# Hand-ordered issue of the Strassen-Winograd FFN: pair products, operand preparation and the down projection under a manual schedule

A Trainium2 kernel in Tile, reviewed for correctness before it was run.

## The reference

~~~python
import jax, jax.numpy as jnp
from jax import lax
import numpy as np
D_MODEL = 1024
BATCH = 1
SEQ = 1024
DEPTH = 1
N_META = 16
HEAD_DIM = 64
MIX_WIDTH = D_MODEL
W_A = MIX_WIDTH // 2
W_B = MIX_WIDTH - W_A
N_HEADS_A = W_A // HEAD_DIM
N_HEADS_B = W_B // HEAD_DIM
CONV_A_WIDTH = 3
CONV_B_WIDTH = 31
IN_PROJ_WIDTH = 3 * W_A + 2 * W_B
D_FF = ((8 * D_MODEL // 3 + 255) // 256) * 256
RMS_EPS = 1e-6
LN_EPS = 1e-5
kernel_name = "hybrid_shortconv_conformer_block"
def rms_norm(x, g):
    xf = x.astype(jnp.float32)
    y = xf * lax.rsqrt(jnp.mean(xf * xf, axis=-1, keepdims=True) + RMS_EPS)
    return (y * g.astype(jnp.float32)).astype(x.dtype)
def layer_norm(x, g, b):
    xf = x.astype(jnp.float32)
    mu = jnp.mean(xf, axis=-1, keepdims=True)
    var = jnp.mean(jnp.square(xf - mu), axis=-1, keepdims=True)
    y = (xf - mu) * lax.rsqrt(var + LN_EPS)
    return (y * g.astype(jnp.float32) + b.astype(jnp.float32)).astype(x.dtype)
def causal_depthwise_conv(u, w):
    k = w.shape[0]
    return lax.conv_general_dilated(
        u, w[:, None, :].astype(u.dtype),
        window_strides=(1,), padding=[(k - 1, 0)],
        dimension_numbers=("NWC", "WIO", "NWC"),
        feature_group_count=u.shape[-1])
def mixer(xn, w_in, conv_a_w, conv_b_w, conv_b_bias, ln_b_gain, ln_b_bias, w_out):
    h = jnp.einsum("btd,de->bte", xn, w_in)
    b_gate, c_gate, h_a, glu_val, glu_gate = jnp.split(
        h, [W_A, 2 * W_A, 3 * W_A, 3 * W_A + W_B], axis=-1)
    y_a = b_gate * causal_depthwise_conv(c_gate * h_a, conv_a_w)
    g = glu_val * jax.nn.sigmoid(glu_gate)
    z = causal_depthwise_conv(g, conv_b_w) + conv_b_bias.astype(g.dtype)
    y_b = jax.nn.silu(layer_norm(z, ln_b_gain, ln_b_bias))
    y = jnp.concatenate([y_a, y_b], axis=-1)
    return jnp.einsum("bte,ed->btd", y, w_out)
def swiglu(xn, w_gate, w_up, w_down):
    a = jnp.einsum("btd,df->btf", xn, w_gate)
    u = jnp.einsum("btd,df->btf", xn, w_up)
    return jnp.einsum("btf,fd->btd", jax.nn.silu(a) * u, w_down)
def setup_inputs(seed: int = 0) -> dict:
    key = jax.random.key(seed)
    ks = jax.random.split(key, 20)
    f32 = jnp.float32
    def nrm(k, shape, scale):
        return jax.random.normal(k, shape, f32) * scale
    def gain(k, n):
        return jnp.ones((DEPTH, n), f32) + 0.05 * jax.random.normal(k, (DEPTH, n), f32)
    return {
        "x": jax.random.normal(ks[0], (BATCH, SEQ, D_MODEL), f32),
        "meta_tokens": nrm(ks[1], (N_META, D_MODEL), 1.0),
        "pre_mix_norm": gain(ks[2], D_MODEL),
        "w_in": nrm(ks[3], (DEPTH, D_MODEL, IN_PROJ_WIDTH), D_MODEL ** -0.5),
        "conv_a_w": nrm(ks[4], (DEPTH, CONV_A_WIDTH, W_A), CONV_A_WIDTH ** -0.5),
        "conv_b_w": nrm(ks[5], (DEPTH, CONV_B_WIDTH, W_B), CONV_B_WIDTH ** -0.5),
        "conv_b_bias": nrm(ks[6], (DEPTH, W_B), 0.02),
        "ln_b_gain": gain(ks[7], W_B),
        "ln_b_bias": nrm(ks[8], (DEPTH, W_B), 0.02),
        "w_out": nrm(ks[9], (DEPTH, MIX_WIDTH, D_MODEL), MIX_WIDTH ** -0.5),
        "post_mix_norm": gain(ks[10], D_MODEL),
        "pre_ffn_norm": gain(ks[11], D_MODEL),
        "w_gate": nrm(ks[12], (DEPTH, D_MODEL, D_FF), D_MODEL ** -0.5),
        "w_up": nrm(ks[13], (DEPTH, D_MODEL, D_FF), D_MODEL ** -0.5),
        "w_down": nrm(ks[14], (DEPTH, D_FF, D_MODEL), D_FF ** -0.5),
        "post_ffn_norm": gain(ks[15], D_MODEL),
    }
def reference(x, meta_tokens, pre_mix_norm, w_in, conv_a_w, conv_b_w, conv_b_bias,
              ln_b_gain, ln_b_bias, w_out, post_mix_norm, pre_ffn_norm,
              w_gate, w_up, w_down, post_ffn_norm):
    b = x.shape[0]
    meta = jnp.broadcast_to(meta_tokens[None].astype(x.dtype), (b, N_META, x.shape[-1]))
    h = jnp.concatenate([meta, x], axis=1)
    for l in range(DEPTH):
        mix = mixer(rms_norm(h, pre_mix_norm[l]), w_in[l], conv_a_w[l], conv_b_w[l],
                    conv_b_bias[l], ln_b_gain[l], ln_b_bias[l], w_out[l])
        h = h + rms_norm(mix, post_mix_norm[l])
        ff = swiglu(rms_norm(h, pre_ffn_norm[l]), w_gate[l], w_up[l], w_down[l])
        h = h + rms_norm(ff, post_ffn_norm[l])
    return h[:, N_META:, :]
_drawn_inputs = setup_inputs
def setup_inputs(seed=0):
    import zlib
    import numpy as np
    out = dict(_drawn_inputs(seed))
    spreads = {}
    factors = {'conv_b_bias': 3.372, 'ln_b_bias': 6.503}
    for name, (base, spread) in spreads.items():
        noise = np.random.default_rng([zlib.crc32(name.encode()), seed]).standard_normal(out[name].shape)
        drawn = base * np.exp(spread * noise) if base else spread * noise
        out[name] = __import__('jax').numpy.asarray(drawn.astype(out[name].dtype))
    for name, factor in factors.items():
        out[name] = (out[name] * factor).astype(out[name].dtype)
    return out
~~~

## The kernel before

This version passed the check below.

~~~python
from contextlib import ExitStack
import concourse.bass as bass
import concourse.tile as tile
from concourse import mybir
from concourse.masks import make_identity
from concourse._compat import with_exitstack
F32 = mybir.dt.float32
F32R = mybir.dt.float32r
I32 = mybir.dt.int32
AF = mybir.ActivationFunctionType
ALU = mybir.AluOpType
PSUM = bass.MemoryType.PSUM
P = 128
D = 1024
SEQ = 1024
META = 16
PAD = 4
TT = PAD + META + SEQ
T3 = TT // 3
CA = 3
CB = 31
TC = SEQ + CA - 1
C3 = TC // 3
G0 = CB - 1 - META - PAD
DFF = 2816
KD = D // P
NF = DFF // P
NP = NF // 2
HALF = SEQ // 2
RMS_EPS = 1e-6
LN_EPS = 1e-5
MAGIC = 1597463007.0
RSCALE = -1.0 / 8192.0
LOW = 2000
HEAD = (1, 6, 7, 7)
O_MIX = 0
O_CA = O_MIX + KD
O_CB = O_CA + 4 * CA
O_CBB = O_CB + 4 * CB
O_LG = O_CBB + 4
O_LB = O_LG + 4
NPAR = O_LB + 4
@with_exitstack
def hybrid_block(ctx: ExitStack, tc: tile.TileContext, xT, x, w_in, w_out, w_gate, w_up, w_down, par, g_post, g_ffn, g_out, out):
    nc = tc.nc
    const = ctx.enter_context(tc.tile_pool(name="const", bufs=1))
    dram = ctx.enter_context(tc.tile_pool(name="dram", bufs=1, space=bass.MemoryType.DRAM))
    wp = ctx.enter_context(tc.tile_pool(name="wp", bufs=3))
    xg = ctx.enter_context(tc.tile_pool(name="xg", bufs=8))
    sm = ctx.enter_context(tc.tile_pool(name="sm", bufs=2))
    tp = ctx.enter_context(tc.tile_pool(name="tp", bufs=5))
    pa = ExitStack()
    aux = pa.enter_context(tc.tile_pool(name="aux", bufs=2, space=PSUM))
    ident = const.tile([P, P], F32, name="ident")
    make_identity(nc, ident)
    pw = aux.tile([P, 512], F32, tag="a", name="warm")
    for i in range(12):
        nc.tensor.matmul(pw[:, :P], ident, ident, start=True, stop=True)
    ones = const.tile([P, P], F32, name="ones")
    nc.vector.memset(ones, 1.0 / 512.0)
    pr = const.tile([P, NPAR], F32, name="pr")
    def big(name, dt=F32R, pool=None):
        return (pool or xg).tile([P, 2 * TT if pool is None else 4 * HALF], dt, tag="x", name=name)
    def blocks(t):
        return t[:, : 4 * HALF].rearrange("p (a b) -> p a b", a=4)
    def load_unit(src, name):
        ws = wp.tile([P, D], F32, tag="ws", name=f"ws_{name}", bufs=3)
        nc.sync.dma_start(ws, src)
        return ws
    def split_unit(ws, name, eng=None):
        wh = wp.tile([P, D], F32R, tag="wh", name=f"wh_{name}")
        wl = wp.tile([P, D], F32R, tag="wl", name=f"wl_{name}")
        nc.scalar.copy(wh, ws)
        (eng or nc.gpsimd).tensor_tensor(wl, ws, wh.bitcast(F32), op=ALU.subtract)
        return wh, wl
    def unit(src, name, eng=None):
        return split_unit(load_unit(src, name), name, eng)
    def mm3(o, lh, ll, rh, rl, start, stop, again=False):
        nc.tensor.matmul(o, lh, rh, start=start, stop=False, skip_group_check=again)
        nc.tensor.matmul(o, lh, rl, start=False, stop=False, skip_group_check=again)
        nc.tensor.matmul(o, ll, rh, start=False, stop=stop, skip_group_check=again)
    def rsqrt_n(ss, inv_n, eps, n, name, more=None):
        v = sm.tile([P, 16], F32, tag="v", name=f"v_{name}")
        b = sm.tile([P, 16], I32, tag="b", name=f"b_{name}")
        s = sm.tile([P, 16], F32, tag="s", name=f"s_{name}")
        t = sm.tile([P, 16], F32, tag="tt", name=f"t_{name}")
        v, b, s, t = v[:, :n], b[:, :n], s[:, :n], t[:, :n]
        nc.vector.tensor_scalar(v, ss, inv_n, eps, op0=ALU.mult, op1=ALU.add)
        if more is not None:
            nc.vector.tensor_scalar(v, more, inv_n, v, op0=ALU.mult, op1=ALU.add)
        nc.vector.tensor_scalar(b, v.bitcast(I32), 1, None, op0=ALU.logical_shift_right)
        nc.vector.tensor_scalar(s.bitcast(I32), b, -1.0, MAGIC, op0=ALU.mult, op1=ALU.add)
        for k in (3.0, 12.0, 768.0):
            if n == 1:
                nc.vector.tensor_scalar(t, s, v, s, op0=ALU.mult, op1=ALU.mult)
            else:
                nc.vector.tensor_tensor(t, s, s, op=ALU.mult)
                nc.vector.tensor_tensor(t, t, v, op=ALU.mult)
            nc.vector.scalar_tensor_tensor(s, t, k, s, op0=ALU.subtract, op1=ALU.mult)
        return s
    p1 = ExitStack()
    ya = ExitStack()
    yap = ya.enter_context(tc.tile_pool(name="yap", bufs=8, side="right"))
    gp = p1.enter_context(tc.tile_pool(name="gp", bufs=4))
    ct = p1.enter_context(tc.tile_pool(name="ct", bufs=2))
    ps1 = p1.enter_context(tc.tile_pool(name="ps1", bufs=2, space=PSUM))
    def units_in(m):
        return w_in[m]
    M_B, M_C, M_H, M_V, M_G = 0, 4, 8, 12, 16
    nc.scalar.dma_start(pr, par)
    xhb = [big(f"xh{j}").rearrange("p (a b) -> p a b", a=2) for j in range(4)]
    xlb = [big(f"xl{j}").rearrange("p (a b) -> p a b", a=2) for j in range(4)]
    for t in xhb + xlb:
        nc.gpsimd.memset(t[:, :, :PAD].bitcast(F32), 0.0)
    xh = [xhb[k // 2][:, k % 2, :] for k in range(KD)]
    xl = [xlb[k // 2][:, k % 2, :] for k in range(KD)]
    def load_x(k):
        t = tp.tile([P, TT], F32, tag="t", name=f"xs{k}")[:, PAD:]
        nc.sync.dma_start(t, xT[k])
        return t
    w0 = {}
    for n in ("g0", "v0"):
        w0[n] = [wp.tile([P, D], dt, tag=tag, name=f"{tag}_in_{n}", bufs=3) for dt, tag in ((F32, "ws"), (F32R, "wh"), (F32R, "wl"))]
    def load_w0(n, m, c):
        nc.sync.dma_start(w0[n][0][:, c], units_in(m)[:, c])
    def split_w0(n, c):
        ws, wh, wl = w0[n]
        nc.scalar.copy(wh[:, c], ws[:, c])
        nc.vector.tensor_tensor(wl[:, c], ws[:, c], wh[:, c].bitcast(F32), op=ALU.subtract)
    sa = [gp.tile([P, G0 + TT], F32, tag="g", name=f"sa{j}")[:, G0 + PAD :] for j in range(2)]
    def split_x(k):
        h, l, t = xh[k][:, PAD:], xl[k][:, PAD:], xs[k]
        g = pr[:, O_MIX + k : O_MIX + k + 1]
        nc.scalar.activation(h, t, AF.Copy, scale=g)
        nc.vector.scalar_tensor_tensor(l, t, g, h.bitcast(F32), op0=ALU.mult, op1=ALU.subtract)
    def square_x(k):
        t = xs[k]
        if k < 2:
            nc.scalar.activation(sa[k], t, AF.Square)
        else:
            nc.scalar.activation(t, t, AF.Square)
            j = int(k in (3, 5))
            (nc.vector, nc.gpsimd)[j].tensor_tensor(sa[j], sa[j], t, op=ALU.add)
    xs = {}
    cut = [slice(0, 2 * P), slice(2 * P, D)]
    for j in range(2):
        load_w0("g0", M_G, cut[j])
        xs[j] = load_x(j)
        load_w0("v0", M_V, cut[j])
    for k in range(2, KD):
        xs[k] = load_x(k)
    for j in range(2):
        split_w0("g0", cut[j])
        split_x(j)
        split_w0("v0", cut[j])
    for k in range(KD):
        if k >= 2:
            split_x(k)
        square_x(k)
    wg0, wv0 = w0["g0"][1:], w0["v0"][1:]
    pg0 = ps1.tile([P, 3, 512], F32, tag="p", name="p_g0")
    pv0 = ps1.tile([P, 3, 512], F32, tag="p", name="p_v0")
    def mm_k(p, w, k, t0, n, parts):
        ks = slice(k * P, (k + 1) * P)
        for j in range(parts):
            ts_ = slice(t0 + j * n, t0 + (j + 1) * n)
            mm3(p[:, j, :n], w[0][:, ks], w[1][:, ks], xh[k][:, ts_], xl[k][:, ts_], k == 0, k == KD - 1)
    for k in range(KD):
        mm_k(pg0, wg0, k, 0, T3, 3)
        mm_k(pv0, wv0, k, 0, T3, 3)
    NT = SEQ // P
    ss = aux.tile([P, 512], F32, tag="a", name="ss_x")
    nc.vector.tensor_tensor(sa[0], sa[0], sa[1], op=ALU.add)
    for i in range(NT + 1):
        c = slice(META + i * P, META + (i + 1) * P) if i < NT else slice(0, META)
        nc.tensor.matmul(ss[: c.stop - c.start, i : i + 1], sa[0][:, c], ones[:, :1], start=True, stop=True)
    sx = sm.tile([P, 16], F32, tag="sx", name="sx")
    nc.gpsimd.memset(sx, 1.0)
    nc.vector.tensor_copy(sx[:, :NT], ss[:, :NT])
    nc.vector.tensor_copy(sx[:META, NT : NT + 1], ss[:META, NT : NT + 1])
    rx = rsqrt_n(sx[:, : NT + 1], 512.0 / D, RMS_EPS, NT + 1, "x")
    rB = gp.tile([P, TT], F32, tag="rB", name="rB", bufs=1)
    nc.gpsimd.memset(rB[:, :PAD], 0.0)
    for i0, i1 in ((NT, NT + 1), (0, 4), (4, 8)):
        pb = aux.tile([P, 512], F32, tag="a", name=f"pb_x{i0}")
        for i in range(i0, i1):
            n = P if i < NT else META
            nc.tensor.transpose(pb[:, (i - i0) * P : (i - i0) * P + n], rx[:n, i : i + 1].broadcast_to([n, P]), ident[:n, :n])
        n = META if i0 == NT else 512
        o = PAD if i0 == NT else PAD + META + i0 * P
        nc.scalar.activation(rB[:, o : o + n], pb[:, :n], AF.Copy, scale=RSCALE)
    r2 = gp.tile([P, TT], F32, tag="r2", name="r2", bufs=1)
    nc.gpsimd.tensor_tensor(r2, rB, rB, op=ALU.mult)
    rB3 = rB.rearrange("p (a b) -> p a b", a=3)
    gpad = []
    def glu(a, pgt, pvt, first):
        sg = tp.tile([P, TT], F32, tag="t", name=f"sg{a}")
        sg3 = sg.rearrange("p (a b) -> p a b", a=3)
        if first:
            nc.scalar.copy(sg3, pgt[:, :, :T3])
            vs = tp.tile([P, TT], F32, tag="t", name=f"vs{a}")
            nc.scalar.copy(vs.rearrange("p (a b) -> p a b", a=3), pvt()[:, :, :T3])
            nc.vector.tensor_tensor(sg, sg, rB, op=ALU.mult)
        else:
            nc.vector.tensor_tensor(sg3, pgt[:, :, :T3], rB3, op=ALU.mult)
        nc.scalar.activation(sg, sg, AF.Sigmoid)
        nc.gpsimd.tensor_tensor(sg, sg, rB, op=ALU.mult)
        gt = gp.tile([P, G0 + TT], F32, tag="g", name=f"g{a}")
        nc.gpsimd.memset(gt[:, :G0], 0.0)
        if first:
            nc.vector.tensor_tensor(gt[:, G0:], vs, sg, op=ALU.mult)
        else:
            nc.vector.tensor_tensor(gt[:, G0:].rearrange("p (a b) -> p a b", a=3), pvt()[:, :, :T3], sg3, op=ALU.mult)
        gpad.append(gt)
    z = [gp.tile([P, SEQ], F32, tag="z", name=f"z{a}") for a in range(4)]
    wb = lambda a, j: pr[:, O_CB + a * CB + j : O_CB + a * CB + j + 1]
    def conv_head(a):
        nc.scalar.activation(z[a], gpad[a][:, 0:SEQ], AF.Identity, scale=wb(a, 0), bias=pr[:, O_CBB + a : O_CBB + a + 1])
        for j in range(1, HEAD[a]):
            t = ct.tile([P, SEQ], F32, tag="ct", name=f"ct{a}{j}")
            nc.scalar.activation(t, gpad[a][:, j : j + SEQ], AF.Copy, scale=wb(a, j))
            nc.gpsimd.tensor_tensor(z[a], z[a], t, op=ALU.add)
    def conv_tail(pieces, psum=True):
        if psum:
            acc = [aux.tile([P, 512], F32, tag="a", name=f"acc{a}{hf}") for a, hf in pieces]
        else:
            acc = [z[a][:, hf * HALF : (hf + 1) * HALF] for a, hf in pieces]
        first = min(HEAD[a] for a, hf in pieces)
        for j in range(first, CB):
            for (a, hf), p in zip(pieces, acc):
                if j < HEAD[a]:
                    continue
                o = z[a][:, hf * HALF : (hf + 1) * HALF]
                s = gpad[a][:, hf * HALF + j : hf * HALF + j + HALF]
                nc.vector.scalar_tensor_tensor(o if j == CB - 1 else p, s, wb(a, j), o if j == HEAD[a] else p, op0=ALU.mult, op1=ALU.add)
    yh, yl = [None] * 8, [None] * 8
    yb = {}
    def chunk_sum(t, src):
        nc.vector.tensor_tensor(t, src(0), src(1), op=ALU.add)
        nc.vector.tensor_tensor(t, t, src(2), op=ALU.add)
        nc.vector.tensor_tensor(t, t, src(3), op=ALU.add)
        return t
    def spread(col, name):
        pb = aux.tile([P, 512], F32, tag="a", name=f"pb_{name}")
        for i in range(4):
            nc.tensor.transpose(pb[:, i * P : (i + 1) * P], col[:, i : i + 1].broadcast_to([P, P]), ident)
        return pb
    def layer_norm(hf):
        hs = slice(hf * HALF, (hf + 1) * HALF)
        zs = chunk_sum(ct.tile([P, SEQ], F32, tag="ct", name=f"zs{hf}")[:, :HALF], lambda a: z[a][:, hs])
        pm = aux.tile([P, 512], F32, tag="a", name=f"pm{hf}")
        nc.tensor.matmul(pm, ones, zs, start=True, stop=True)
        sq = [ct.tile([P, SEQ], F32, tag="ct", name=f"sq{hf}{i}") for i in range(2)]
        for a in range(4):
            nc.vector.tensor_tensor(z[a][:, hs], z[a][:, hs], pm, op=ALU.subtract)
            nc.scalar.activation(sq[a // 2][:, (a % 2) * HALF : (a % 2 + 1) * HALF], z[a][:, hs], AF.Square)
        vs = chunk_sum(sq[0][:, :HALF], lambda a: sq[a // 2][:, (a % 2) * HALF : (a % 2 + 1) * HALF])
        pst = aux.tile([P, 512], F32, tag="a", name=f"pst{hf}")
        for i in range(4):
            nc.tensor.matmul(pst[:, i : i + 1], vs[:, i * P : (i + 1) * P], ones[:, :1], start=True, stop=True)
        var = sm.tile([P, 16], F32, tag="var", name=f"var{hf}")
        nc.vector.tensor_copy(var[:, :4], pst[:, :4])
        r = rsqrt_n(var[:, :4], 1.0, LN_EPS, 4, f"ln{hf}")
        pv = spread(r, f"r{hf}")
        for a in range(4):
            if yh[4 + a] is None:
                if a % 2 == 0:
                    for j in "hl":
                        yb[j] = big(f"yb{j}{a}")[:, : 2 * SEQ].rearrange("p (a b) -> p a b", a=2)
                yh[4 + a] = yb["h"][:, a % 2, :]
                yl[4 + a] = yb["l"][:, a % 2, :]
            zz = z[a][:, hs]
            nc.vector.scalar_tensor_tensor(zz, zz, RSCALE, pv, op0=ALU.mult, op1=ALU.mult)
            nc.scalar.activation(zz, zz, AF.Silu, scale=pr[:, O_LG + a : O_LG + a + 1], bias=pr[:, O_LB + a : O_LB + a + 1])
            nc.scalar.copy(yh[4 + a][:, hs], zz)
            nc.vector.tensor_tensor(yl[4 + a][:, hs], zz, yh[4 + a][:, hs].bitcast(F32), op=ALU.subtract)
    def later():
        return tc.high_priority(offset=-LOW)
    glu(0, pg0, lambda: pv0, True)
    with later():
        conv_head(0)
    def proj(m, name, t0, n, parts):
        w = unit(units_in(m), name)
        p = ps1.tile([P, 3, 512], F32, tag="p", name=f"p_{name}")
        for k in range(KD):
            mm_k(p, w, k, t0, n, parts)
        return p
    def background(a):
        with later():
            conv_head(a)
            if a == 1:
                conv_tail([(0, 0), (0, 1)])
            elif a == 2:
                conv_tail([(1, 0), (2, 0)])
            elif a == 3:
                conv_tail([(3, 0), (1, 1)])
    for a in range(1, 4):
        pgt = proj(M_G + a, f"in_g{a}", 0, T3, 3)
        glu(a, pgt, lambda: proj(M_V + a, f"in_v{a}", 0, T3, 3), False)
        background(a)
    T0 = PAD + META
    rC = r2[:, T0 - CA + 1 :]
    rS = rB[:, T0:]
    for a in range(4):
        pc = proj(M_C + a, f"in_c{a}", T0 - CA + 1, C3, 3)
        cs = tp.tile([P, TT], F32, tag="t", name=f"cs{a}")[:, :TC]
        cs3 = cs.rearrange("p (a b) -> p a b", a=3)
        nc.scalar.copy(cs3, pc[:, :, :C3])
        nc.gpsimd.tensor_tensor(cs, cs, rC, op=ALU.mult)
        ph = proj(M_H + a, f"in_h{a}", T0 - CA + 1, C3, 3)
        nc.vector.tensor_tensor(cs3, ph[:, :, :C3], cs3, op=ALU.mult)
        wa = lambda j: pr[:, O_CA + a * CA + j : O_CA + a * CA + j + 1]
        cv = tp.tile([P, TT], F32, tag="t", name=f"cv{a}")[:, :SEQ]
        nc.scalar.activation(cv, cs[:, 0:SEQ], AF.Copy, scale=wa(0))
        for j in range(1, CA):
            u = tp.tile([P, TT], F32, tag="t", name=f"u{a}{j}")[:, :SEQ]
            nc.scalar.activation(u, cs[:, j : j + SEQ], AF.Copy, scale=wa(j))
            nc.gpsimd.tensor_tensor(cv, cv, u, op=ALU.add)
        nc.gpsimd.tensor_tensor(cv, cv, rS, op=ALU.mult)
        pb = proj(M_B + a, f"in_b{a}", T0, HALF, 2)
        cv2 = cv.rearrange("p (a b) -> p a b", a=2)
        nc.vector.tensor_tensor(cv2, pb[:, 0:2, :], cv2, op=ALU.mult)
        h = yap.tile([P, SEQ], F32R, tag="y", name=f"yh{a}")
        l = yap.tile([P, SEQ], F32R, tag="y", name=f"yl{a}")
        nc.scalar.copy(h, cv)
        nc.vector.tensor_tensor(l, cv, h.bitcast(F32), op=ALU.subtract)
        yh[a], yl[a] = h, l
        if a == 1:
            layer_norm(0)
            with later():
                conv_tail([(2, 1), (3, 1)], psum=False)
    gB = {}
    for name, src in (("post", g_post), ("ffn", g_ffn)):
        t = tp.tile([P, TT], F32, tag="t", name=f"gB_{name}")[:, :D]
        nc.scalar.dma_start(t, src.broadcast_to([P, D]))
        nc.scalar.mul(t, t, RSCALE)
        gB[name] = t
    layer_norm(1)
    p1.close()
    bp = ctx.enter_context(tc.tile_pool(name="bp", bufs=2))
    p2 = ExitStack()
    hp = p2.enter_context(tc.tile_pool(name="hp", bufs=4))
    ps2 = pa.enter_context(tc.tile_pool(name="ps2", bufs=6, space=PSUM))
    jp = ya.enter_context(tc.tile_pool(name="jp", bufs=2))
    hd = [dram.tile([P, D], F32, tag=f"hd{i}", name=f"hd{i}") for i in range(KD)]
    def leave_psum(i, p):
        jk = jp.tile([P, D], F32, tag="jk", name=f"jk{i}")
        s1 = sm.tile([P, 16], F32, tag="s1", name=f"s1_{i}", bufs=3)
        for q in range(2):
            d = slice(q * 512, (q + 1) * 512)
            sq = jp.tile([P, 512], F32, tag="sq", name=f"sq{i}{q}")
            nc.scalar.activation(sq, p[q], AF.Square, accum_out=s1[:, q : q + 1])
            nc.vector.tensor_tensor(jk[:, d], p[q], gB["post"][:, d], op=ALU.mult)
        return jk, s1
    def post_mix(i, jk, s1):
        h = hp.tile([P, D], F32, tag="h", name=f"h{i}")
        nc.sync.dma_start(h, x[i * P : (i + 1) * P, :])
        r1 = rsqrt_n(s1[:, 0:1], 1.0 / D, RMS_EPS, 1, f"pm{i}", s1[:, 1:2])
        nc.vector.scalar_tensor_tensor(h, jk, r1, h, op0=ALU.mult, op1=ALU.add)
        nc.sync.dma_start(hd[i], h)
        return h
    raw = {}
    def ffn_norm(i, h):
        n = tp.tile([P, TT], F32, tag="t", name=f"hn{i}")[:, :D]
        s2 = sm.tile([P, 16], F32, tag="s2", name=f"s2_{i}")
        nc.scalar.activation(n, h, AF.Square, accum_out=s2[:, 0:1])
        r2 = rsqrt_n(s2[:, 0:1], 1.0 / D, RMS_EPS, 1, f"pf{i}")
        nc.vector.scalar_tensor_tensor(n, h, r2, gB["ffn"], op0=ALU.mult, op1=ALU.mult)
        c = slice((i % 4) * P, (i % 4 + 1) * P)
        for q in range(2):
            pt = aux.tile([P, 512], F32, tag="a", name=f"pt{i}_{q}")
            for k in range(4):
                nc.tensor.transpose(pt[:, k * P : (k + 1) * P], n[:, (4 * q + k) * P : (4 * q + k + 1) * P], ident)
            p4 = pt.rearrange("p (a b) -> p a b", a=4)
            nc.scalar.copy(raw[q, i // 4][:, :, c], p4)
            if (q, i // 4) == (0, 0):
                nc.vector.tensor_copy(B11[0][:, :, c], p4)
                nc.vector.tensor_tensor(B11[1][:, :, c], p4, B11[0][:, :, c].bitcast(F32), op=ALU.subtract)
    B11 = [blocks(big(f"B11{j}", pool=bp)) for j in "hl"]
    for q, t in ((0, 0), (1, 1), (0, 1), (1, 0)):
        raw[q, t] = blocks(big(f"raw{q}{t}", F32))
    for grp in ((0, 1, 2), (3, 4, 5), (6, 7)):
        pm = {i: [ps2.tile([P, 512], F32, tag="p", name=f"po{i}{q}") for q in range(2)] for i in grp}
        for k in range(KD):
            w = unit(w_out[k], f"o{grp[0]}_{k}")
            for i in grp:
                c = slice(i * P, (i + 1) * P)
                for q in range(2):
                    d = slice(q * 512, (q + 1) * 512)
                    mm3(pm[i][q], yh[k][:, c], yl[k][:, c], w[0][:, d], w[1][:, d], k == 0, k == KD - 1)
        left = {i: leave_psum(i, pm[i]) for i in grp}
        for i in grp:
            ffn_norm(i, post_mix(i, *left[i]))
    ya.close()
    p2.close()
    pa.close()
    rp = ctx.enter_context(tc.tile_pool(name="rp", bufs=5, side="right", reuse_waits="tile"))
    st = ctx.enter_context(tc.tile_pool(name="st", bufs=13, reuse_waits="tile"))
    psf = ctx.enter_context(tc.tile_pool(name="psf", bufs=8, space=PSUM, reuse_waits="tile"))
    def bank(name):
        return psf.tile([P, 512], F32, tag="p", name=name)
    def piece(name):
        return st.tile([P, 512], F32, tag="s", name=name)
    def add(o, a, b, eng=None):
        (eng or nc.vector).tensor_tensor(o, a, b, op=ALU.add)
    def sub(o, a, b, eng=None):
        (eng or nc.vector).tensor_tensor(o, a, b, op=ALU.subtract)
    def mul(o, a, b, eng=None):
        (eng or nc.vector).tensor_tensor(o, a, b, op=ALU.mult)
    n_ops = [0]
    def operand(src, name):
        t = wp.tile([P, 2, 512], F32R, tag=("wh", "wl")[n_ops[0] % 2], name=f"op_{name}")
        n_ops[0] += 1
        nc.scalar.copy(t[:, 0, :], src)
        sub(t[:, 1, :], src, t[:, 0, :].bitcast(F32))
        return t
    def split_big(src, name, pools):
        o = [blocks(big(f"{name}{j}", pool=p)) for j, p in zip("hl", pools)]
        for h in range(2):
            s = slice(2 * h, 2 * h + 2)
            nc.scalar.copy(o[0][:, s, :], src[:, s, :])
            sub(o[1][:, s, :], src[:, s, :], o[0][:, s, :].bitcast(F32))
        return o
    def halves(f, o, a, b):
        for h in range(2):
            s = slice(2 * h, 2 * h + 2)
            f(o[:, s, :], a[:, s, :], b[:, s, :])
    X = {1: B11}
    r11, r21, r12, r22 = raw[0, 0], raw[1, 0], raw[0, 1], raw[1, 1]
    X[2] = split_big(r21, "B21", (None, None))
    halves(sub, r11, r12, r11)
    X[5] = split_big(r11, "T1", (None, None))
    halves(sub, r11, r22, r11)
    X[6] = split_big(r11, "T2", (rp, rp))
    X[3] = split_big(r22, "B22", (rp, rp))
    halves(sub, r12, r22, r12)
    halves(sub, r21, r21, r11)
    X[7] = split_big(r12, "T3", (None, None))
    X[4] = split_big(r21, "T4", (None, rp))
    names = ("A11", "A12", "A22", "S1", "S2", "S3", "S4")
    gd = {n: [dram.tile([P, 512], F32, tag=f"gd{n}_{j}", name=f"gd{n}_{j}") for j in range(NP)] for n in names}
    class Pair:
        def __init__(self, j):
            self.j, self.w, self.pb, self.v = j, [], {}, {}
            for m, src in enumerate((w_gate, w_up)):
                u = []
                for i in range(2):
                    if (m + i) % 2:
                        t = tp.tile([P, TT], F32, tag="t", name=f"u{j}{m}{i}")[:, :D]
                    else:
                        t = wp.tile([P, D], F32, tag="ws", name=f"u{j}{m}{i}")
                    nc.sync.dma_start(t, src[i * NP + j])
                    u.append(t)
                self.w.append((u[0][:, :512], u[0][:, 512:], u[1][:, :512], u[1][:, 512:]))
        def a_side(self, n, m):
            a11, a12, a21, a22 = self.w[m]
            if n == 1:
                s = a11
            elif n == 6:
                s1 = self.v["S1", m] = piece(f"S1{self.j}{m}")
                add(s1, a21, a22)
                sub(a21, a11, a21)
                sub(a11, s1, a11)
                s = a11
            elif n == 2:
                s = a12
            elif n == 5:
                s = self.v["S1", m]
            elif n == 7:
                s = a21
            elif n == 3:
                sub(a12, a12, a11)
                s = a12
            else:
                s = a22
            return operand(s, f"{n}_{self.j}{m}")
        def product(self, n):
            ops = [self.a_side(n, m) for m in range(2)]
            where = {1: "x1", 2: "x1", 6: "y1", 5: "y2", 7: "x2", 4: "x2", 3: "y3"}[n]
            for m in range(2):
                if n not in (2, 4):
                    self.pb[where, m] = bank(f"{where}{self.j}{m}")
                p = self.pb[where, m]
                for k in range(4):
                    ks = slice(k * P, (k + 1) * P)
                    mm3(p, ops[m][:, 0, ks], ops[m][:, 1, ks], X[n][0][:, k, :], X[n][1][:, k, :], n not in (2, 4) and k == 0, k == 3, n in (2, 4))
            for m in range(2):
                self.leave(n, m, self.pb[where, m])
        def leave(self, n, m, p):
            v, j = self.v, self.j
            if n == 1:
                v["U2", m] = piece(f"U2{j}{m}")
                nc.scalar.copy(v["U2", m], p)
            elif n == 6:
                add(v["U2", m], p, v["U2", m])
            elif n == 2:
                if m == 0:
                    v["G11"] = piece(f"G11{j}")
                    nc.scalar.activation(v["G11"], p, AF.Silu)
                else:
                    mul(v["G11"], p, v["G11"])
                    self.store("A11", v["G11"])
            elif n == 5:
                v["U4", m] = piece(f"U4{j}{m}")
                add(v["U4", m], p, v["U2", m])
            elif n == 7:
                v["C22", m] = piece(f"C22{j}{m}")
                add(v["C22", m], p, v["U4", m])
                self.glu("C22", m)
            elif n == 3:
                add(v["U4", m], p, v["U4", m])
                self.glu("U4", m)
            else:
                add(v["U2", m], p, v["U2", m])
                self.glu("U2", m)
                if m == 1:
                    self.sums()
        def glu(self, c, m):
            v = self.v
            if m == 0:
                nc.scalar.activation(v[c, 0], v[c, 0], AF.Silu)
            else:
                mul(v[c, 0], v[c, 0], v[c, 1], nc.gpsimd)
        def store(self, name, t):
            nc.sync.dma_start(gd[name][self.j], t)
        def sums(self):
            v = self.v
            g11, g12, g21, g22 = v["G11"], v["U2", 0], v["U4", 0], v["C22", 0]
            self.store("A12", g12)
            self.store("A22", g22)
            s1 = piece(f"GS1{self.j}")
            add(s1, g21, g22, nc.gpsimd)
            self.store("S1", s1)
            sub(g21, g11, g21, nc.gpsimd)
            self.store("S3", g21)
            s2 = piece(f"GS2{self.j}")
            sub(s2, s1, g11, nc.gpsimd)
            self.store("S2", s2)
            s4 = piece(f"GS4{self.j}")
            sub(s4, g12, s2, nc.gpsimd)
            self.store("S4", s4)
    first = [Pair(0), Pair(1)]
    for n in (1, 2):
        for q in first:
            q.product(n)
    for q in first:
        for n in (6, 5, 7, 3, 4):
            q.product(n)
    for j in range(2, NP):
        q = Pair(j)
        for n in (1, 6, 2, 5, 7, 3, 4):
            q.product(n)
    gO = tp.tile([P, TT], F32, tag="t", name="gB_out")[:, :D]
    nc.scalar.dma_start(gO, g_out.broadcast_to([P, D]))
    nc.scalar.mul(gO, gO, RSCALE)
    wd = []
    for j in range(NP):
        t = big(f"wd{j}", F32, {0: bp, 1: bp, 2: rp, 3: rp, 10: rp}.get(j))[:, : 2 * D].rearrange("p (a b) -> p a b", a=4)
        nc.sync.dma_start(t, w_down[j].rearrange("p a (b c) -> p (a b) c", b=2))
        wd.append([t[:, i, :] for i in range(4)])
    sp = [[sm.tile([P, 16], F32, tag="sp", name=f"sp{i}", bufs=8)] for i in range(8)]
    hold = {n: blocks(big(n, F32, p)) for n, p in (("E1", rp), ("E5", rp), ("D11", None), ("D22", None))}
    E1, E5, D11, D22 = (hold[n] for n in ("E1", "E5", "D11", "D22"))
    QX = [bank(f"qx{i}") for i in range(4)]
    QY = [bank(f"qy{i}") for i in range(4)]
    def squares(i, dh, src):
        jk = piece(f"jo{i}{dh}")
        nc.scalar.activation(jk, src, AF.Square, accum_out=sp[i][0][:, dh : dh + 1])
    def write(ti, parts):
        s = sp[ti][0]
        h = tp.tile([P, TT], F32, tag="t", name=f"hr{ti}")[:, :D]
        nc.sync.dma_start(h, hd[ti])
        r = rsqrt_n(s[:, 0:1], 1.0 / D, RMS_EPS, 1, f"out{ti}", s[:, 1:2])
        for q, y in enumerate(parts):
            dq = slice(q * 512, (q + 1) * 512)
            if q == 1:
                nc.scalar.activation(y, y, AF.Copy, scale=r)
                add(y, y, h[:, dq], nc.gpsimd)
            else:
                nc.vector.scalar_tensor_tensor(y, y, r, h[:, dq], op0=ALU.mult, op1=ALU.add)
            nc.sync.dma_start(out[ti * P : (ti + 1) * P, dq], y)
    def down(n, an, bside, banks, begin, leave):
        late = []
        for j in range(NP):
            a = piece(f"a{n}_{j}")
            nc.sync.dma_start(a, gd[an][j])
            oa = operand(a, f"da{n}_{j}")
            ob = operand(bside(j), f"db{n}_{j}")
            late.append((j, oa, ob))
            if j >= NP - 2:
                continue
            for i in range(4):
                c = slice(i * P, (i + 1) * P)
                mm3(banks[i], oa[:, 0, c], oa[:, 1, c], ob[:, 0, :], ob[:, 1, :], begin and j == 0, False, not begin)
        for i in range(4):
            c = slice(i * P, (i + 1) * P)
            for j, oa, ob in late[-2:]:
                mm3(banks[i], oa[:, 0, c], oa[:, 1, c], ob[:, 0, :], ob[:, 1, :], False, j == NP - 1, not begin)
            leave(i, banks[i])
    g0, g1 = gO[:, :512], gO[:, 512:]
    def in_place(f, o, a, b):
        def made(j):
            f(wd[j][o], wd[j][a], wd[j][b])
            return wd[j][o]
        return made
    def leave5(i, p):
        nc.scalar.copy(E5[:, i, :], p)
    def leave1(i, p):
        nc.scalar.copy(E1[:, i, :], p)
    def leave2(i, p):
        squares(i, 0, p)
        mul(D11[:, i, :], p, g0)
    def leave6(i, p):
        add(E1[:, i, :], p, E1[:, i, :])
        sub(E5[:, i, :], E1[:, i, :], E5[:, i, :], nc.gpsimd)
    def leave7(i, p):
        t = D22[:, i, :]
        add(t, p, E1[:, i, :])
        squares(4 + i, 1, t)
        mul(t, t, g1, nc.gpsimd)
    def leave3(i, p):
        t = E1[:, i, :]
        add(t, p, t)
        squares(i, 1, t)
        mul(t, t, g1, nc.gpsimd)
        write(i, (D11[:, i, :], t))
    def leave4(i, p):
        t = E5[:, i, :]
        add(t, p, t)
        squares(4 + i, 0, t)
        mul(t, t, g0)
        write(4 + i, (t, D22[:, i, :]))
    down(1, "A11", lambda j: wd[j][0], QX, True, leave1)
    down(5, "S1", in_place(sub, 0, 1, 0), QY, True, leave5)
    down(2, "A12", lambda j: wd[j][2], QX, False, leave2)
    down(6, "S2", in_place(sub, 0, 3, 0), QY, False, leave6)
    down(7, "S3", in_place(sub, 1, 3, 1), QX, True, leave7)
    down(3, "S4", lambda j: wd[j][3], QY, True, leave3)
    down(4, "A22", in_place(sub, 2, 2, 0), QX, False, leave4)
_OUT = (1, SEQ, D)
def kernel(**inputs):
    import numpy as np
    import concourse.bacc as bacc
    from concourse.bass_utils import run_bass_kernel_spmd
    a = {k: np.asarray(v) for k, v in inputs.items()}
    def cols(v, n):
        v = v.reshape(-1, n, P)
        return np.transpose(v, (2, 1, 0)).reshape(P, -1)
    x = a["x"][0]
    tokens = np.concatenate([a["meta_tokens"], x], axis=0)
    par = np.concatenate(
        [
            cols(a["pre_mix_norm"], KD),
            cols(a["conv_a_w"][0], 4),
            cols(a["conv_b_w"][0], 4),
            cols(a["conv_b_bias"], 4),
            cols(a["ln_b_gain"], 4),
            cols(a["ln_b_bias"], 4),
        ],
        axis=1,
    )
    def units(w, n):
        return w.reshape(KD, P, n, P).transpose(2, 1, 0, 3).reshape(n, P, D)
    arrays = {
        "xT": np.ascontiguousarray(tokens.T).reshape(KD, P, META + SEQ),
        "x_tok": x,
        "w_in_u": units(a["w_in"][0], 20),
        "w_out_u": a["w_out"][0].reshape(KD, P, D),
        "w_gate_u": units(a["w_gate"][0], NF),
        "w_up_u": units(a["w_up"][0], NF),
        "w_down_u": a["w_down"][0].reshape(2, NP, P, D).transpose(1, 2, 0, 3),
        "par": par,
        "g_post": a["post_mix_norm"],
        "g_ffn": a["pre_ffn_norm"],
        "g_out": a["post_ffn_norm"],
    }
    arrays = {k: np.ascontiguousarray(v) for k, v in arrays.items()}
    nc = bacc.Bacc("TRN2", target_bir_lowering=False, num_devices=1)
    args = [nc.dram_tensor(k, v.shape, mybir.dt.from_np(v.dtype), kind="ExternalInput").ap() for k, v in arrays.items()]
    args.append(nc.dram_tensor("out", (SEQ, D), F32, kind="ExternalOutput").ap())
    with tile.TileContext(nc, schedule_with_timeline_sim=True) as tc:
        hybrid_block(tc, *args)
    r = run_bass_kernel_spmd(nc, [arrays], core_ids=[0])
    return r.results[0]["out"].reshape(_OUT)
~~~

## The change

The feed-forward stage stops relying on the scheduler's priorities and is issued in an explicit software-pipelined order inside `tc.manual_schedule()`. Operand splits for a product are written two steps ahead (`LEAD = 2`). The PSUM evacuation of each product is returned as a closure and written after the next product's matmuls, so that the tensor engine always has work queued. The down projection becomes a flat `work` list, with gate tiles loaded six steps ahead and bank evacuations delayed past the first matmuls of the next block.

~~~diff
--- before.py
+++ after.py
@@ -473,20 +473,18 @@
                 s = a12
             else:
                 s = a22
             return operand(s, f"{n}_{self.j}{m}")
-        def product(self, n):
-            ops = [self.a_side(n, m) for m in range(2)]
+        def product(self, n, ops):
             where = {1: "x1", 2: "x1", 6: "y1", 5: "y2", 7: "x2", 4: "x2", 3: "y3"}[n]
             for m in range(2):
                 if n not in (2, 4):
                     self.pb[where, m] = bank(f"{where}{self.j}{m}")
                 p = self.pb[where, m]
                 for k in range(4):
                     ks = slice(k * P, (k + 1) * P)
                     mm3(p, ops[m][:, 0, ks], ops[m][:, 1, ks], X[n][0][:, k, :], X[n][1][:, k, :], n not in (2, 4) and k == 0, k == 3, n in (2, 4))
-            for m in range(2):
-                self.leave(n, m, self.pb[where, m])
+            return lambda: [self.leave(n, m, self.pb[where, m]) for m in range(2)]
         def leave(self, n, m, p):
             v, j = self.v, self.j
             if n == 1:
                 v["U2", m] = piece(f"U2{j}{m}")
@@ -538,19 +536,31 @@
             self.store("S2", s2)
             s4 = piece(f"GS4{self.j}")
             sub(s4, g12, s2, nc.gpsimd)
             self.store("S4", s4)
-    first = [Pair(0), Pair(1)]
-    for n in (1, 2):
-        for q in first:
-            q.product(n)
-    for q in first:
-        for n in (6, 5, 7, 3, 4):
-            q.product(n)
-    for j in range(2, NP):
-        q = Pair(j)
-        for n in (1, 6, 2, 5, 7, 3, 4):
-            q.product(n)
+    order_ = ExitStack()
+    order_.enter_context(tc.manual_schedule())
+    pairs = {0: Pair(0), 1: Pair(1)}
+    order = [(j, n) for n in (1, 2) for j in range(2)] + [(j, n) for j in range(2) for n in (6, 5, 7, 3, 4)]
+    order += [(j, n) for j in range(2, NP) for n in (1, 6, 2, 5, 7, 3, 4)]
+    def a_side(s):
+        if s >= len(order):
+            return
+        j, n = order[s]
+        if n == 1 and 2 <= j + 1 < NP and j:
+            pairs[j + 1] = Pair(j + 1)
+        made[s] = [pairs[j].a_side(n, m) for m in range(2)]
+    made = {}
+    LEAD = 2
+    last = None
+    for s in range(LEAD):
+        a_side(s)
+    for s, (j, n) in enumerate(order):
+        done = pairs[j].product(n, made.pop(s))
+        if last:
+            last()
+        a_side(s + LEAD)
+        last = done
     gO = tp.tile([P, TT], F32, tag="t", name="gB_out")[:, :D]
     nc.scalar.dma_start(gO, g_out.broadcast_to([P, D]))
     nc.scalar.mul(gO, gO, RSCALE)
     wd = []
@@ -578,26 +588,46 @@
                 add(y, y, h[:, dq], nc.gpsimd)
             else:
                 nc.vector.scalar_tensor_tensor(y, y, r, h[:, dq], op0=ALU.mult, op1=ALU.add)
             nc.sync.dma_start(out[ti * P : (ti + 1) * P, dq], y)
+    work, made, loads = [], {}, {}
     def down(n, an, bside, banks, begin, leave):
-        late = []
-        for j in range(NP):
-            a = piece(f"a{n}_{j}")
-            nc.sync.dma_start(a, gd[an][j])
-            oa = operand(a, f"da{n}_{j}")
-            ob = operand(bside(j), f"db{n}_{j}")
-            late.append((j, oa, ob))
-            if j >= NP - 2:
-                continue
-            for i in range(4):
+        for j in range(NP - 2):
+            work.append([n, j, an, bside, [(banks[i], i, j, begin and j == 0, False, not begin, None) for i in range(4)]])
+        work.append([n, NP - 2, an, bside, []])
+        work.append([n, NP - 1, an, bside, [(banks[i], i, j, False, j == NP - 1, not begin, leave) for i in range(4) for j in (NP - 2, NP - 1)]])
+    def load(s):
+        if s < len(work):
+            n, j, an = work[s][:3]
+            loads[s] = piece(f"a{n}_{j}")
+            nc.sync.dma_start(loads[s], gd[an][j])
+    def sides(s):
+        if s < len(work):
+            n, j, an, bside, _ = work[s]
+            made[n, j] = operand(loads.pop(s), f"da{n}_{j}"), operand(bside(j), f"db{n}_{j}")
+    def run():
+        AHEAD = 6
+        for s in range(AHEAD):
+            load(s)
+        for s in range(LEAD):
+            sides(s)
+        left = []
+        for s, (n, _, _, _, mms) in enumerate(work):
+            for bank_, i, j, b, e, again, leave in mms:
                 c = slice(i * P, (i + 1) * P)
-                mm3(banks[i], oa[:, 0, c], oa[:, 1, c], ob[:, 0, :], ob[:, 1, :], begin and j == 0, False, not begin)
-        for i in range(4):
-            c = slice(i * P, (i + 1) * P)
-            for j, oa, ob in late[-2:]:
-                mm3(banks[i], oa[:, 0, c], oa[:, 1, c], ob[:, 0, :], ob[:, 1, :], False, j == NP - 1, not begin)
-            leave(i, banks[i])
+                oa, ob = made[n, j]
+                mm3(bank_, oa[:, 0, c], oa[:, 1, c], ob[:, 0, :], ob[:, 1, :], b, e, again)
+                if e:
+                    left.append((leave, i, bank_))
+            load(s + AHEAD)
+            if s + LEAD < len(work):
+                sides(s + LEAD)
+            if mms and not mms[-1][4]:
+                for f, i, bank_ in left:
+                    f(i, bank_)
+                left = []
+        for f, i, bank_ in left:
+            f(i, bank_)
     g0, g1 = gO[:, :512], gO[:, 512:]
     def in_place(f, o, a, b):
         def made(j):
             f(wd[j][o], wd[j][a], wd[j][b])
@@ -636,8 +666,10 @@
     down(6, "S2", in_place(sub, 0, 3, 0), QY, False, leave6)
     down(7, "S3", in_place(sub, 1, 3, 1), QX, True, leave7)
     down(3, "S4", lambda j: wd[j][3], QY, True, leave3)
     down(4, "A22", in_place(sub, 2, 2, 0), QX, False, leave4)
+    run()
+    order_.close()
 _OUT = (1, SEQ, D)
 def kernel(**inputs):
     import numpy as np
     import concourse.bacc as bacc
~~~

## The check

The check is the build for the chip, then a run in the instruction-level simulator with its race detector on. The run must end, and the outputs must be finite and agree with the reference within bounds. The ways it can end:

A. it passes
B. a data race: two accesses to the same memory (SBUF, PSUM or DRAM) that nothing orders, a PSUM bank conflict among them
C. a semaphore race: a wait that different increments can meet, or an increment or clear that is not ordered with a wait and can change what the wait sees
D. deadlock or hang: instructions wait on each other for ever, whether the build finds the cycle, the simulator stops, or the run times out
E. NaN or inf turns up in an output or on the way
F. wrong values: finite, but they differ from the reference by more than the check allows
G. a read of memory that was never written or still holds another tile's data, or an access out of bounds
H. the build refuses the kernel: no space, an operand or instruction that the hardware rules do not allow, or a check of the builder such as low-precision accumulation
I. the chip stops the program with an error

## The review, before the run

**Deferred evacuations (least trust).** `product` no longer evacuates its banks. It returns `lambda: [self.leave(n, m, self.pb[where, m]) for m in range(2)]`. The loop runs `done = pairs[j].product(...)`, then `if last: last()`, then `last = done`. Step s therefore issues the evacuation of step s-1.

`order` has 4 + 10 + 9·7 = 77 entries, so there are 77 products. Only 76 closures are called, because after the loop the next statement is `gO = tp.tile(...)` and nothing calls `last()` again. The lost closure belongs to entry 76, which is (10, 4).

For n = 4, `leave` adds the product into `U2`, applies `glu("U2", m)` and at m = 1 calls `self.sums()`. That method holds the only stores to `gd["A12"][10]`, `["A22"][10]`, `["S1"][10]`, `["S3"][10]`, `["S2"][10]` and `["S4"][10]`. `A11` is safe, since it is stored at n = 2.

The down phase loads every j from 0 to 10 with `nc.sync.dma_start(loads[s], gd[an][j])`. Down 1 reads `A11` and is fine. Down 5 at j = 10 reads `gd["S1"][10]`, a DRAM tile that no instruction writes. Downs 2, 6, 7, 3 and 4 do the same with their own tiles. If the build lets this through and no check stops the read itself, the simulator supplies NaN, which reaches QY and then the output.

**Order of bank reuse, for the closures that run.** n = 2 accumulates on n = 1's bank, and n = 4 on n = 7's.
- For j ≥ 2 the issue order is product 1, product 6, leave 1, product 2, so leave 1 precedes the accumulation.
- For the first two pairs, leave(0,1) follows product(1,1) and precedes product(0,2).
- Leave 7 follows product 3 and precedes product 4.
- At most six of the eight banks are live.

**Operand slots.** Each step takes one `wh` and one `wl` slot of three. Steps s+1 and s+2 are live when `a_side(s+2)` is written, and step s may still be running. The slot reused is that of s-1, whose matmuls are already issued. In the down phase the empty NP-2 item leaves items 9, 10 and 11 live, which is exactly three.

**Weight slots.** Pairs 0, 1 and 2 are all requested before the first product, which makes six `ws` tiles on three slots and six `t` tiles on five.
- Pair 1's second `ws` load waits for `a_side(0,3)`, and pair 2's second waits for `a_side(1,3)`. Later stores queue behind them on sync.
- With per-engine order this resolves. Pair 1's second `ws` is first needed at (1,6), after pair 0 has released it.
- Pieces held meanwhile peak near 11 of 13.
- In steady state, pair j+1's second `ws` waits for `a_side(j,3)`, with about 11 pieces live.
- If the manual schedule demanded one global order for slots, the build would report a deadlock here.

**Down-phase order.** `mms[-1][4]` is the stop flag, so pending evacuations run after the next block's first item.
- leave1 comes after the first QY work of down 5 and before down 2 touches QX.
- leave5 precedes down 6, leave2 precedes down 7's restart of QX, leave6 precedes down 3, and leave7 precedes down 4.
- The final `left` is flushed after the loop, a step that the pair loop lacks.

**In-place weights.** `sides` runs in `work` order, so `wd[j][0]` is consumed by down 1 before down 5 overwrites it.

**Pools.** `xg` holds six `wd` tiles plus D11 and D22, which is eight. `rp` holds three `wd` tiles plus E1 and E5, which is five. In the down phase six loads plus `jo` pieces fit in 13. `t` holds gO and up to four `hr`.

**Numerics.** The arithmetic and three-term splits are unchanged.

The missing last evacuation is certain from the code. What remains uncertain is whether it is reported as a read of unwritten memory, as NaN, or behind a slot deadlock.

A 2%, B 1%, C 1%, D 14%, E 28%, F 3%, G 45%, H 5%, I 1%

Forecast: G.

## The result

The version produced NaN or inf.

~~~text
NonfiniteError: gdS1_10_3345 has 65536 nan elements, 100%
~~~

## The repair

A later version passed the same check. Against the failing version:

~~~diff
--- before.py
+++ after.py
@@ -610,6 +610,7 @@
             load(s)
         for s in range(LEAD):
             sides(s)
+        last()
         left = []
         for s, (n, _, _, _, mms) in enumerate(work):
             for bank_, i, j, b, e, again, leave in mms:
~~~

## Why

The pair loop runs one evacuation late and stops one short. `product` used to evacuate its own banks; it now returns `lambda: [self.leave(n, m, self.pb[where, m]) for m in range(2)]`. Each trip issues a product, then `if last: last()`, then `last = done`. Trip s therefore issues the evacuation of trip s-1, and no later trip issues that of the final one.

The count follows from the code. `order` has 4 entries from the first comprehension, 10 from the second and 9·7 = 63 from the third, 77 in all. On the first trip `last` is `None`, so the loop makes 76 calls for 77 products. The closure left over belongs to entry 76, which is (10, 4), since `NP` is 11 and 4 ends the tuple of the third comprehension. The next statement after the loop is `gO = tp.tile(...)`, and nothing in `down`, `load`, `sides` or `run` calls `last`.

That closure matters beyond its bank. In `leave`, n = 4 adds the product into `U2`, calls `self.glu("U2", m)` and at m = 1 calls `self.sums()`. `sums` issues the only stores of `A12`, `A22`, `S1`, `S3`, `S2` and `S4` for a pair. For pair 10 none of the six is issued. `A11` is stored at n = 2, so it survives.

The down projection still reads all eleven tiles of each name through `nc.sync.dma_start(loads[s], gd[an][j])`. `down(1, "A11", ...)` fills work items 0 to 10, all backed by stores. `down(5, "S1", ...)` fills items 11 to 21, and item 21 reads `gd["S1"][10]`. It is the first item in the list with no writer. The simulator fills unwritten memory with NaN, and the message names that tile: `gdS1_10_3345 has 65536 nan elements, 100%`. A tile of [128, 512] has 65536 elements, so the whole tile was never written.

The repair is one line, `last()`, placed in `run` after the first six loads and two `sides` calls and before the work loop. `run` reads the enclosing `last`, which still holds the closure of (10, 4). The call issues the missing adds, activation and multiply, the arithmetic of `sums` and its six stores. It comes before every load that needs them: item 21 is loaded by `load(s + AHEAD)` at s = 15. The loads issued before it are items 0 to 5, all `A11`.

The place also comes before the first matmul into `QX`. `QX` and `QY` claim all eight buffers of `psf`, while pair 10's last two banks still have to be read by this closure. A call after matmuls into all eight would put the readers of those banks later in code than their next writers. That order was not run. A call directly after the pair loop looks equivalent, not run.

This is a cure: the stores now exist, and the repaired version passed the comparison with the reference as well as the finiteness check. `manual_schedule`, `LEAD`, `AHEAD`, the flat `work` list and the delayed bank evacuations stand unchanged in the passing version, so none of them is the fault.

The evidence does not show whether the NaN was flagged when the DMA read the tile or at another point.

## On a chip

Yes, by the code: no instruction writes the six tiles of pair 10, so the loads would bring in whatever those HBM bytes held, and all four output quadrants would include terms computed from those bytes. Nothing in the program would raise an error for it; it would show as wrong values, or as non-finite ones if the stale bytes led to such. No run on a chip is shown.

## The review in hindsight

The review found the cause exactly. It counted 77 products against 76 closures, named (10, 4) as the lost one, listed the six stores in `sums`, and picked `gd["S1"][10]` as the first bad read in down 5. The tool named that tile.

It chose another letter. Its own text says "the simulator supplies NaN, which reaches QY and then the output", which is case E, yet it gave G 45% and E 28%. The `gd` tiles are allocated once each, `bufs=1` with a separate tag for every tile, and nothing else had used the slot. No other tile's data could be found there and no address was out of bounds. That left only the never-written part of G, which in this run was reported as NaN.

The 14% on deadlock rested on the slot order of the pieces and weight tiles. The run got past the build to a NaN, and the repaired version, with the same slot order apart from the three pieces that the added call takes, ended.

## What to carry to other kernels

When a loop is changed to finish the work of trip s-1 during trip s, count the calls against the trips and look for the flush after the loop. The down loop of this kernel has one and the pair loop did not. Then list every store inside the deferred step and find the reader of its last instance. In this run a tile that was read but had no writer left in the code showed up as 100% NaN in the simulator.
